# A change to a kernel

A Trainium2 kernel in Tile. Each change is traced through the code before it is run; then its result is given, and at the end why.

## The inputs

From the reference program:

~~~python
D_MODEL = 1024
BATCH = 1
SEQ = 512
DEPTH = 1
SSD_INNER = 2 * D_MODEL
SSD_HEAD_DIM = 64
SSD_HEADS = SSD_INNER // SSD_HEAD_DIM
SSD_GROUPS = 8
SSD_HEADS_PER_GROUP = SSD_HEADS // SSD_GROUPS
SSD_STATE = 128
SSD_CONV = 4
SSD_CHUNK = 128
SSD_CONV_DIM = SSD_INNER + 2 * SSD_GROUPS * SSD_STATE
SC_WIDTH = D_MODEL
SC_KERNEL = 3
N_EXPERTS = 64
TOP_K = 8
N_EXPERT_GROUPS = 8
TOPK_EXPERT_GROUPS = 4
D_EXPERT = 256
ROUTED_SCALE = 2.5
MOE_BLOCK = 128
LN_EPS = 1e-5
RMS_EPS = 1e-5
ALPHA = (2.0 * DEPTH) ** 0.25
BETA = (8.0 * DEPTH) ** -0.25
_IN_SIZES = (SSD_INNER, SSD_CONV_DIM, SSD_HEADS, SC_WIDTH, SC_WIDTH, SC_WIDTH, D_MODEL, D_MODEL)
IN_COLS = int(sum(_IN_SIZES))
IN_SPLITS = [int(v) for v in np.cumsum(_IN_SIZES)[:-1]]
DEPTH_2 = 2
N_MIXERS = 2
N_A = (DEPTH_2 + 1) // 2
N_B = DEPTH_2 // 2
A_HEADS = 16
A_QK_DIM = 64
A_V_DIM = 64
A_KV_RANK = 256
IDX_HEADS = 8
IDX_DIM = 64
TOPK_MAX = 256
A_IN = A_SPLITS[-1] + IDX_HEADS
B_HEADS = 8
B_HEAD_DIM = 64
def setup_inputs(seed=0):
    out = dict(first_inputs(seed))
    for name, value in second_inputs(seed + 1).items():
        if name != "x":
            out[name + "_2"] = value
    return out
def setup_inputs(seed=0):
    import zlib
    import numpy as np
    out = dict(_drawn_inputs(seed))
    spreads = {}
    factors = {'ssd_conv_b': 8.0,
     'ssd_D': 8.0,
     'ssd_norm_w': 3.74,
     'ada_b_2': 3.578,
     'a_kv_norm_2': 8.0,
     'b_subln_2': 8.0}
    for name, (base, spread) in spreads.items():
        noise = np.random.default_rng([zlib.crc32(name.encode()), seed]).standard_normal(out[name].shape)
        drawn = base * np.exp(spread * noise) if base else spread * noise
        out[name] = __import__('jax').numpy.asarray(drawn.astype(out[name].dtype))
    for name, factor in factors.items():
        out[name] = (out[name] * factor).astype(out[name].dtype)
    return out
~~~

## The kernel

This version passes the check below. Parts that the changes do not touch are left out, as marked.

~~~python
import math
from contextlib import ExitStack
from itertools import chain
import numpy as np
import concourse.bass as bass
import concourse.tile as tile
from concourse import mybir
F32 = mybir.dt.float32
F32R = mybir.dt.float32r
BF16 = mybir.dt.bfloat16
I32 = mybir.dt.int32
AF = mybir.ActivationFunctionType
OP = mybir.AluOpType
# ... lines 14 to 16 left out
D = 1024
NE = 64
T = 512
NT = 4
KT = 8
ALPHA = 2.0 ** 0.25
# ... lines 23 to 36 left out
def layout(x):
# ... lines 38 to 52 left out
    z, xs, B, C, dt, sb, sc, sh, ga, gb = np.split(
# ... lines 54 to 118 left out
def body(tc, ins, out, stop=None, dump=None):
    nc = tc.nc
    top = ExitStack()
    V, S, G, PE = nc.vector, nc.scalar, nc.gpsimd, nc.tensor
    def pool(st, name, bufs=1, **kw):
        return st.enter_context(tc.tile_pool(name=name, bufs=bufs, reuse_waits="tile", **kw))
    def dpool(st, name):
        return st.enter_context(tc.tile_pool(name=name, bufs=1, space=DRAM))
    def dma(dst, src):
        return nc.sync.dma_start(dst, src)
    with top:
# ... lines 130 to 132 left out
        def psum(tag="mm", bufs=4, shape=(128, 512)):
            return pp.tile(list(shape), F32, tag=tag, bufs=bufs, name=tag)
        cst = cp.tile([128, 4, 128], F32, name="cst")
        dma(cst, ins["k_cst"])
        ident, tri_u, tri_sl, ones = (cst[:, i, :] for i in range(4))
# ... lines 138 to 142 left out
            def tile(s, dt=F32, bufs=2):
                return p.tile([128, n], dt, name="rs_" + s, tag=f"rs_{s}{n}", bufs=bufs)
# ... lines 145 to 156 left out
        def split(raw, hi, lo, eng=V):
# ... lines 158 to 165 left out
                r = self.rp.tile([128, 1024], F32, tag="raw", bufs=self.raw, name="raw")
# ... lines 167 to 190 left out
        def lin_half(ws, act, z, ps, ns=range(4)):
# ... lines 192 to 202 left out
        def bn(p, xt, st=None):
# ... lines 204 to 221 left out
        def ada_acc(p, w, j, cs, eng, bufs, n, q, ab=1):
# ... lines 223 to 265 left out
        def mod_unit(p, name, w, brow, bcol, cs, plus, j, eng, n=1):
            mod_sum()
            waiting.append((p, ada_acc(p, w, j, cs, eng, 1 + 2 * n, n, G, n), name, brow, bcol, plus, j))
        class Ahead:
# ... lines 270 to 275 left out
            def step(self):
# ... lines 277 to 291 left out
                if now:
                    waiting.append((self.p, acc, name, brow, bcol, plus, j))
# ... lines 294 to 307 left out
        hl_t = hp.tile([128, KT, T], F32R, name="hlo")
# ... lines 309 to 316 left out
        with ExitStack() as st:
# ... lines 318 to 325 left out
            class Ada:
                def __init__(self, j):
                    self.j, self.raw, self.n = j, [], 0
                    for n in range(4):
                        self.raw.append(p.tile([128, 2, 512], F32, name="w_ada", bufs=8))
# ... lines 331 to 353 left out
                def total(self):
                    for t in self.sums:
                        self.columns(t, ones[:, 0:1])
# ... lines 357 to 396 left out
            for j in (2, 1, 3):
                last, u = u, Ada(j)
# ... lines 399 to 432 left out
        with ssd as st:
# ... lines 434 to 524 left out
                Dr = r["D"] = sp.tile([128, 4], F32, tag="Dr", bufs=2, name="Dr")
# ... lines 526 to 628 left out
            def output(half):
                act = [t[half * 8:half * 8 + 8] for t in yn]
                for mc in range(4):
# ... lines 632 to 641 left out
                    for a in range(2):
                        ps.append(lin_a(wy, a, act, 6, stop=False))
                        yield
                    act = [t[half * 8:half * 8 + 8] for t in yn]
                    for a in range(2):
                        m = mc * 2 + a
                        lin_a(wy, a, act, 8, ps[a], 6)
                        if half:
                            V.tensor_add(ma[m], ps[a], ma[m])
                            V.scalar_tensor_tensor(ma[m], tg[a], 1.0, ma[m], op0=OP.add, op1=OP.mult)
# ... lines 652 to 654 left out
            def run(gen, n=None):
                for _ in range(n or 1000):
# ... lines 657 to 663 left out
            for g in range(8):
# ... lines 665 to 667 left out
                for n, _ in enumerate(scan(g)):
# ... lines 669 to 672 left out
                for n, _ in enumerate(fill):
# ... lines 674 to 678 left out
        def row(p, tag, src, **kw):
            r = p.tile([128, D], F32, name=tag, tag=tag, **kw)
            load_row(r, src)
            return r
        h2d = dr.tile([T, D], F32, name="h2d")
        x1d = dr.tile([T, D], F32, name="x1d")
        Rd = dr.tile([T + 128, D], F32, name="Rd")
# ... lines 686 to 694 left out
        with ExitStack() as st:
            sp = pool(st, "sc")
            scw = sp.tile([128, KT, 3], F32, name="scw")
            dma(scw, ins["sc_conv_w"])
            rbd = dr.tile([16, 128, 640], F32, name="rbd")
            rb_ = ap_.tile([32, 16], F32, name="rb_")
            dma(rb_, ins["rel_bias"])
            bk = ap_.tile([32, 512], F32, name="bk")
            dma(bk, ins["k_bucket"])
            rs_ = ap_.tile([16, 640], F32, name="rs_")
            ps = psum("sm", 2)
# ... lines 706 to 710 left out
            pad = ap_.tile([128, 4, NE, 2], F32, name="pad")
            V.memset(pad, 0.0)
            V.tensor_copy(pad.bitcast(I32)[:, :, :, 0],
                          tok[:, 0:1][:, :, None].to_broadcast([128, 4, NE]))
            dma(Td.rearrange("(b s e) t -> s b (e t)", b=4, s=128),
# ... lines 716 to 718 left out
            for a in range(2):
                dma(Rd[T:T + 128, a * 512:(a + 1) * 512], zero)
# ... lines 721 to 735 left out
            for ip in range(4):
                us = []
                for a in range(2):
# ... lines 739 to 746 left out
                    S.activation(u, cc, AF.Copy, scale=scw[:, i, 2:3])
                    more.step()
                    for s in (1, 2):
                        V.scalar_tensor_tensor(u[:, s:], cc[:, :T - s], scw[:, i, 2 - s:3 - s],
                                               u[:, s:], op0=OP.mult, op1=OP.add)
                    us.append(u)
                wb = next(ws)
                q = slice(ip * 4, ip * 4 + 4)
# ... lines 755 to 761 left out
            for mc in range(4):
# ... lines 763 to 768 left out
                for a in range(2):
                    pg = lin_a(wg, a, hT)
                    t = sp.tile([128, T], F32, tag="cc", bufs=2, name="tg")
                    S.activation(t, pg, AF.Tanh, scale=0.5)
                    tg.append(t)
                wy = next(ws)
                for a in range(2):
# ... lines 776 to 778 left out
                    V.scalar_tensor_tensor(m2, tg[a], 1.0, py, op0=OP.add, op1=OP.mult)
                    V.tensor_add(m2, m2, ma[m])
                    S.activation(actT[0][m], m2, AF.Copy, scale=0.5)
# ... lines 782 to 789 left out
        def token_tiles():
            return [xp.tile([128, D], F32, tag=f"x{i}", name=f"x{i}") for i in range(NT)]
        xt = token_tiles()
        for i, t in enumerate(xt):
            dma(t, ins["x"][i * 128:(i + 1) * 128, :])
        if stop == "merged":
            return dump(locals())
        def out_proj(src, act, i, cache, nk=KT, eng=V):
            while src is not None and len(cache) < 4:
                cache.append(w.get(src[len(cache)], n=2, eng=eng))
            s = slice(i * 128, (i + 1) * 128)
            ps = [psum(), psum()]
            for n in range(2):
                cols = slice(n * 512, (n + 1) * 512)
# ... lines 804 to 808 left out
        def residual(p, ps, i, g, alpha, acc=None):
            t = p.tile([128, D], F32, tag="rt", bufs=4, name="res")
            for n in range(2):
                c = slice(n * 512, (n + 1) * 512)
                V.tensor_mul(t[:, c], ps[n], g[:, c])
            V.scalar_tensor_tensor(t, xt[i], alpha, t, op0=OP.mult, op1=OP.add, accum_out=acc)
            return t
        def stats(p, src, st=None):
            mv = bn(p, src, st)
            r = rsqrt(p, mv[:, 1:2], 1, 1.0, LN_EPS)
            b = p.tile([128, 1], F32, name="nb", tag="nb", bufs=3)
            V.tensor_scalar(b, mv[:, 0:1], r, -1.0, op0=OP.mult, op1=OP.mult)
            return r, b
        latest = {}
        def to_hT(p, src, i, a=None, b=None):
            s = slice(i * 128, (i + 1) * 128)
            for kh in range(2):
                ps = psum("tr", 2)
                for k in range(4):
                    kk = kh * 4 + k
                    PE.transpose(ps[:, k * 128:(k + 1) * 128], src[:, kk * 128:(kk + 1) * 128], ident)
                q = slice(kh * 4, kh * 4 + 4)
                f = ps.rearrange("p (k t) -> p k t", k=4)
                if a is not None:
                    g = f
                    f = p.tile([128, 4, 128], F32, name="hf", tag="hf", bufs=2)
                    for k in range(4):
                        c = slice(kh * 4 + k, kh * 4 + k + 1)
                        S.activation(f[:, k, :], g[:, k, :], AF.Identity, scale=a[:, c], bias=b[:, c])
                latest["act"] = S.copy(hh_t[:, q, s], f)
                latest["dve"] = V.tensor_sub(hl_t[:, q, s], f, hh_t[:, q, s].bitcast(F32))
        cnt = cp.tile([128, NE], I32, name="cnt")
        lnc = cp.tile([128, 2, 5, KT], F32, name="lnc")
        dma(lnc[:, 0], ins["ln_g_col"].rearrange("n p k -> p n k"))
        dma(lnc[:, 1], ins["ln_b_col"].rearrange("n p k -> p n k"))
        with ExitStack() as st:
            p = pool(st, "o1")
            rw = p.tile([128, KT, NE], F32, tag="rt", bufs=4, name="rw")
            dma(rw, ins["router_w"])
            rwh = p.tile([128, KT, NE], F32R, name="rwh")
            rwl = p.tile([128, KT, NE], F32R, name="rwl")
            split(rw, rwh, rwl)
            rb = p.tile([128, NE], F32, name="rb")
            load_row(rb, ins["router_bias"])
            ei = p.tile([128, NE], F32, name="ei")
            G.iota(ei, pattern=[[1, NE]], base=1, channel_multiplier=0,
                   allow_small_or_imprecise_dtypes=True)
            sl_t = p.tile([128, 128], BF16, name="sl_t")
            V.tensor_sub(sl_t, tri_u, ident)
# ... lines 858 to 860 left out
            def small(name, shape=(128, NE), dt=F32, p=p, bufs=2):
                return p.tile(list(shape), dt, name=name, bufs=bufs)
            def logits(i):
                s = slice(i * 128, (i + 1) * 128)
                lg = psum("sm", 2)[:, :NE]
# ... lines 866 to 869 left out
            def choose(i, lg):
                sg = small("sg")
                V.tensor_scalar_max(sg, lg, -87.0)
                S.activation(sg, sg, AF.Exp, scale=-1.0)
# ... lines 874 to 897 left out
                selb.append(p.tile([128, NE], BF16, name=f"selb{i}"))
                V.tensor_copy(selb[i], sel)
                gsum = small("gsum", (128, 1))
                V.tensor_tensor_reduce(gate, sg, sel, 1.0, 0.0, OP.mult, OP.add, gsum)
                V.reciprocal(gsum, gsum)
                return sel, gate, gsum
            def place(i, sel, gate, gsum):
                q = psum("sm", 2)[:, :NE]
# ... lines 906 to 909 left out
                V.scalar_tensor_tensor(rk, q, 64.0, ei, op0=OP.mult, op1=OP.add)
                V.tensor_mul(rk, rk, sel)
                r8, ix = small("r8", (128, 8)), small("ix", (128, 8), I32, lists, 4)
# ... lines 913 to 915 left out
                V.tensor_copy(pl.bitcast(I32)[:, :, 0], tok[:, i + 1:i + 2].to_broadcast([128, 8]))
                V.tensor_scalar(gate, gate, gsum, 2.5, op0=OP.mult, op1=OP.mult)
                for j in range(8):
                    jk = small("jk", bufs=1)
                    V.scalar_tensor_tensor(jk, rk, r8[:, j:j + 1], gate, op0=OP.is_equal,
                                           op1=OP.mult, accum_out=pl[:, j, 1:2])
                for j in range(8):
# ... lines 923 to 925 left out
                    for o_ in sc:
                        tc.declare_no_dep(d.ins, o_.ins, reason="other rows")
                    sc.append(d)
# ... lines 929 to 934 left out
            def norms(i, ps):
                sm = p.tile([128, 2], F32, name="sm", bufs=2)
                t = residual(p, ps, i, g1, ALPHA, sm[:, 0:1])
                for src, a, b, dst in ((t, l1g, l1b, xt[i]), (xt[i], s2, b2, t)):
                    nb = p.tile([128, 3], F32, name="nb3", bufs=2)
                    V.tensor_scalar(nb[:, 0:1], sm[:, 0:1], -1.0 / D, None, op0=OP.mult)
                    S.activation(dst, src, AF.Square, bias=nb[:, 0:1], accum_out=nb[:, 1:2])
                    r = rsqrt(p, nb[:, 1:2], 1, 1.0 / D, LN_EPS)
                    if i < 2:
                        V.tensor_mul(nb[:, 2:3], nb[:, 0:1], r)
                        S.activation(t, src, AF.Identity, scale=r, bias=nb[:, 2:3])
                        G.tensor_mul(t, t, a)
                        r = 1.0
                    else:
                        V.scalar_tensor_tensor(t, src, nb[:, 0:1], a, op0=OP.add, op1=OP.mult)
                    V.scalar_tensor_tensor(dst, t, r, b, op0=OP.mult, op1=OP.add,
                                           accum_out=sm[:, 0:1])
                dma(h2d[i * 128:(i + 1) * 128, :], t)
                dma(x1d[i * 128:(i + 1) * 128, :], xt[i])
                return t
            with tc.manual_schedule(engines={mybir.EngineType.PE}):
# ... lines 956 to 958 left out
                def after(i):
                    to_hT(p, t[i], i)
# ... lines 961 to 964 left out
                after(0)
# ... lines 966 to 968 left out
                after(1)
                psh = [psum() for _ in range(4)]
# ... lines 971 to 973 left out
                after(2)
# ... lines 975 to 977 left out
                after(3)
# ... lines 979 to 981 left out
            q = psum("sm", 2)[:, :NE]
            for j in range(NT):
                PE.matmul(q, one_b, selb[j], start=(j == 0), stop=(j == NT - 1))
            V.tensor_copy(cnt, q)
        wxst.close()
        mid.close()
        if stop == "x1":
            return dump(locals())
        moe = top.enter_context(ExitStack())
        mp = pool(moe, "moe", side="right")
        raws = {}
        ahead = []
        def fetch(e, a):
            if e < NE:
                ahead.append((e, a))
                if len(ahead) > 2 and ahead[-3] in raws:
                    nc.sync.value_load(raws[ahead[-3]][0:1, 0:1].bitcast(I32))
                r = raws[e, a] = mp.tile([128, 2048], F32, tag="raw", bufs=7, name="raw")
                dma(r, ins["w_dn"][e] if a == 2 else ins["w_gu"][e, a])
# ... lines 1001 to 1006 stand in the diff
                for a in range(3):
                    if (e, a) < (1, 2):
                        fetch(e, a)
            G.dma_start(tt.rearrange("p b e t -> p b (e t)"),
                        Td.rearrange("(b s e) t -> s b (e t)", b=4, s=128))
            sh = ([], [])
            for m in range(2):
                pg, pu = psh[m], psh[2 + m]
                th = p.tile([128, T], F32, name=f"sth{m}")
                S.activation(th, pg, AF.Tanh, scale=0.5)
                V.scalar_tensor_tensor(th, th, 1.0, pg, op0=OP.add, op1=OP.mult)
                V.tensor_mul(th, pu, th)
                a_h = p.tile([128, T], F32R, name=f"sah{m}")
                a_l = p.tile([128, T], F32R, name=f"sal{m}")
                S.activation(a_h, th, AF.Copy, scale=0.5)
                V.scalar_tensor_tensor(a_l, th, 0.5, a_h.bitcast(F32), op0=OP.mult,
                                       op1=OP.subtract)
                sh[0].append(a_h)
                sh[1].append(a_l)
            wsd = w.get(ins["sh_down"][0], n=2)
            for i in range(NT):
                ps = out_proj(None, sh, i, [wsd], nk=2)
                y = p.tile([128, D], F32, name="shy", bufs=2)
                for n in range(2):
                    S.copy(y[:, n * 512:(n + 1) * 512], ps[n])
                dma(Rd[i * 128:(i + 1) * 128, :], y)
        wst.close()
        hst.close()
        with ExitStack() as st:
# ... lines 1036 to 1039 left out
            def halve_to(ts, e, a, z, eng=V):
                split(raws[e, a][:, z * 1024:(z + 1) * 1024], *ts[z], eng)
            def add_halves(ts, e, a):
                for z in ts:
                    for o, t in enumerate(z):
                        if a < 2:
                            gu.setdefault(e, ([], []))[o].extend([t[:, 0:512], t[:, 512:1024]])
                        else:
                            dn.setdefault(e, ([], []))[o].append(t)
            def halve(e, a, engs=(V, V)):
                ts = [hl_tiles(), hl_tiles()]
                for z in range(2):
                    halve_to(ts, e, a, z, engs[z])
                add_halves(ts, e, a)
                del raws[e, a]
            def index(b, e, n):
                return bass.IndirectOffsetOnAxis(ap=tt.bitcast(I32)[0:n, b, e, 0:1], axis=0)
# ... lines 1057 to 1060 left out
            def scatter(e, b, y, n=128):
                G.indirect_dma_start(out=Rd, out_offset=index(b, e, n), in_=y[0:n, :],
                                     in_offset=None, compute_op=OP.add)
            def rows(e):
                return G.value_load(cnt[0:1, e:e + 1], min_val=0, max_val=T)
            def fewest(e, f, *a):
                n = rows(e)
                def choose(lo, hi):
                    if hi - lo == 16:
                        return f(e, 0, *a, hi)
                    mid = (lo + hi) // 2
                    with tc.If(n > mid) as c:
                        choose(mid, hi)
                    with c.Else():
                        choose(lo, mid)
                choose(0, 128)
            def first_rows(e):
                fewest(e, gather, xg[e % 3])
            def more_rows(e):
                with tc.If(rows(e) > 128):
                    gather(e, 1, xg[3 + e % 2])
            class Rows:
# ... lines 1083 to 1085 left out
                def turn(self):
                    for k in range(KT):
                        PE.transpose(self.banks[k // 4][:, k % 4 * 128:(k % 4 + 1) * 128],
                                     self.buf[:, k * 128:(k + 1) * 128], ident)
                def halves(self):
                    for kh, ps in enumerate(self.banks):
# ... lines 1092 to 1101 left out
            def act(ps, e, b):
                a = ea[min(b, 1)]
                S.activation(a, ps[:, :256], AF.Tanh, scale=0.5)
                V.scalar_tensor_tensor(a, a, 1.0, ps[:, :256], op0=OP.add, op1=OP.mult)
                V.scalar_tensor_tensor(a, a, tt[:, b, e, 1:2], ps[:, 256:512], op0=OP.mult,
                                       op1=OP.mult)
                return a
            def act_t(a, pt):
                for z in range(2):
                    PE.transpose(pt[:, z * 128:(z + 1) * 128], a[:, z * 128:(z + 1) * 128], ident)
            def act_halves(pt):
                hi, lo = aT
                S.activation(hi, pt[:, :256], AF.Copy, scale=0.5)
                V.scalar_tensor_tensor(lo, pt[:, :256], 0.5, hi.bitcast(F32), op0=OP.mult,
                                       op1=OP.subtract)
            def down(w, pair):
                for n, ps in enumerate(pair):
                    c = slice(n * 512, (n + 1) * 512)
                    for z in range(2):
                        s = slice(z * 128, (z + 1) * 128)
                        mm3(ps, aT[0][:, s], aT[1][:, s], w[0][z][:, c], w[1][z][:, c], z == 0, z == 1)
            def down_out(pair, y):
                for n, ps in enumerate(pair):
                    S.copy(y[:, n * 512:(n + 1) * 512], ps)
            def rows_out(x="", n=1):
                return p.tile([128, D], F32, tag="ey" + x, bufs=n, name="ey")
            def more_blocks(e, x, y, b=2):
                x.turn()
                if b == 2:
                    with tc.If(rows(e) > 384):
# ... lines 1132 to 1138 left out
                down_out((bank_x, bank_y), y)
                scatter(e, b, y)
# ... lines 1141 to 1149 left out
                    more_rows(e)
            xT = Rows(xg[0], [psum("tr", 2) for _ in range(2)])
            xT.turn()
            xT.halves()
            E = mybir.EngineType
            bank_g, *pair, bank_x = (psum() for _ in range(4))
            bank_t, bank_y = (psum("sm", 2) for _ in range(2))
            for t in (*pair, bank_t, bank_y):
                V.memset(t, 0.0)
            y = None
            def count(e):
                return nc.values_load(cnt[0:1, e:e + 1], min_val=0, max_val=T,
                                      engines=[E.PE, E.Activation, E.DVE, E.Pool])
            def hint(e):
                if e < NE:
                    tc.mark_branch_hint_location(f"first{e}", counts[e] > 128, [E.PE])
# ... lines 1166 to 1171 stand in the diff
                        load_row(spare[j // 2][:, j % 2 * D:(j % 2 + 1) * D], src)
# ... lines 1173 to 1178 stand in the diff
                    fetch(e + 2, 1)
                    n = counts[e]
                    if e + 1 < NE:
                        counts[e + 1] = count(e + 1)
                    gate_up(gu[e], xT, bank_g)
                if e + 3 < NE:
                    first_rows(e + 3)
                if 0 < e <= NE:
                    act_halves(bank_t)
                if e < NE:
# ... lines 1189 to 1198 stand in the diff
                if not last:
                    halve(e + 1, 0)
                    xT = Rows(xg[(e + 1) % 3], [psum("tr", 2) for _ in range(2)])
                    gu1 = [hl_tiles()]
                a = act(bank_g, e, 0)
                yx = rows_out("x")
                x = Rows(xg[3 + e % 2], (bank_x, bank_y))
                with tc.If(n > 128, label=f"first{e}") as c:
                    hint(e + 1)
                    x.turn()
                    with tc.If(rows(e) > 256):
                        gather(e, 2, x.buf)
                    x.halves()
                    if e:
                        down(dn[e - 1], pair)
                    gate_up(gu[e], x, bank_x)
                    if not last:
# ... lines 1216 to 1218 left out
                    if not last:
# ... lines 1220 to 1224 left out
                    down_out((bank_x, bank_y), yx)
                    scatter(e, 1, yx)
                    with tc.If(n > 256):
                        more_blocks(e, x, yx)
                        if not last:
                            xT.halves()
                with c.Else():
                    hint(e + 1)
                    if not last:
                        xT.turn()
                        xT.halves()
                    if e:
                        down(dn[e - 1], pair)
                    act_t(a, bank_t)
                    if not last:
                        halve_to(gu1, e + 1, 1, 0)
                if not last:
                    gu1.append(hl_tiles())
# ... lines 1243 to 1248 stand in the diff
            return dump(locals())
        hst = top.enter_context(ExitStack())
        hp = pool(hst, "hact2")
        hh_t = hp.tile([128, KT, T], F32R, name="hhi2")
        hl_t = hp.tile([128, KT, T], F32R, name="hlo2")
        hhi, hlo = ([t[:, k, :] for k in range(KT)] for t in (hh_t, hl_t))
        hT = (hhi, hlo)
        w = W(hst, raw=2, hl=8)
        def norm_rows(p, n, name=None, sc=0, sh=0, rows=None, tags=("lg", "lb"), **kw):
            if rows:
                lg, lb = rows
            else:
                lg = row(p, tags[0], ins["ln_g_2"][n:n + 1], **kw)
                lb = row(p, tags[1], ins["ln_b_2"][n:n + 1], **kw)
            if name is None:
                return lg, lb, None, None
            A, B = (hp.tile([128, KT], F32, name=nm("AB")) for _ in range(2))
# ... lines 1266 to 1270 left out
        def finish(p, t, i, rows, bufs=4, st=None):
            lg, lb, A, B = rows
            xn = t
            if t is xt[i]:
                xn = p.tile([128, D], F32, name="xn", tag="rt", bufs=bufs)
            r, b = st or stats(p, t)
            if A is not None:
                S.activation(xn, t, AF.Identity, scale=r, bias=b)
                to_hT(p, xn, i, A, B)
                G.tensor_mul(xt[i], xn, lg)
                G.tensor_add(xt[i], xt[i], lb)
                return
            for n in range(2):
                c = slice(n * 512, (n + 1) * 512)
                S.activation(xn[:, c], t[:, c], AF.Identity, scale=r, bias=b)
                e = G if i < NT - 1 else V
                e.tensor_mul(xt[i][:, c], xn[:, c], lg[:, c])
                e.tensor_add(xt[i][:, c], xt[i][:, c], lb[:, c])
# ... lines 1289 to 1325 stand in the diff
            return dump(locals())
        def both(b):
            m = (4 - b) * 128
            return (3 - b, slice(0, m)), (b, slice(m, 640))
        def bias_head(p, h, b):
            t = p.tile([128, 640], F32, name="bt_", tag="bt_", bufs=3)
            a = rbd[:, :, :]
            for i, c in both(b):
                n = (i + 1) * 128
                dma(t[:, c], bass.AP(tensor=a.tensor, offset=a.offset + h * 128 * 640 + 127 + T - n,
                                     ap=[[639, 128], [1, n]]))
            return t
        def keep(ps, z, s, scale=None):
            q, f = slice(z * 4, z * 4 + 4), ps.rearrange("p (k t) -> p k t", k=4)
            if scale is None:
                S.copy(hh_t[:, q, s], f)
                V.tensor_sub(hl_t[:, q, s], f, hh_t[:, q, s].bitcast(F32))
            else:
                S.activation(hh_t[:, q, s], f, AF.Copy, scale=scale)
                V.scalar_tensor_tensor(hl_t[:, q, s], f, scale, hh_t[:, q, s].bitcast(F32),
                                       op0=OP.mult, op1=OP.subtract)
        def out_norm(w_src, l, sub, rows_src):
            with ExitStack() as st:
                p = pool(st, "on")
                g = row(p, "gr", mod(f"l{l}", 2 + 3 * sub))
                rows = norm_rows(p, *rows_src)
                cache = []
                for i in range(NT):
                    ps = out_proj(w_src, hT, i, cache)
                    finish(p, residual(p, ps, i, g, DNA), i, rows)
        def attend(n, engines, *parts):
            with tc.manual_schedule(engines=engines):
                for u in range(2 * n + max(d for _, d in parts)):
# ... lines 1359 to 1361 left out
        def exp_less_max(P, q, bias, least, total):
            V.tensor_tensor_reduce(P, q, bias, -1.0, 3.0e38, OP.add, OP.min, least)
            S.activation(P, P, AF.Exp, scale=-1.0, bias=least, accum_out=total)
        def turn_all(p, P, b):
            PT = p.tile([128, 640], F32, name="PT", bufs=2)
            for i, c in both(b):
                pt = psum("tr", 2)[:, :c.stop - c.start]
                for j in range(i + 1):
                    k = slice(c.start + j * 128, c.start + (j + 1) * 128)
                    PE.transpose(pt[:, j * 128:(j + 1) * 128], P[:, k], ident)
                S.copy(PT[:, c], pt)
            return PT
        with ExitStack() as att:
            with ExitStack() as st:
# ... lines 1376 to 1383 left out
                with ExitStack() as s2:
                    q_ = pool(s2, "proj")
                    later = q_.tile([128, 128], F32, name="later")
                    V.tensor_sub(later, tri_u, ident)
# ... lines 1388 to 1395 left out
                    dma(ik[64:, :], ik[:64, :])
                    S.activation(iwT[64:72, :], ps[64:72, :], AF.Copy, scale=8.0 ** -0.5 * 64.0 ** -0.5)
                    ps = psum("sm", 2)
                    for i in range(NT):
                        PE.transpose(ps[:, i * 8:(i + 1) * 8], iwT[64:72, i * 128:(i + 1) * 128],
                                     ident[64:72, 64:72])
                    S.copy(iw, ps[:, :32].rearrange("p (i h) -> p i h", i=NT))
                    def latents():
                        wc = w.get(ins["a_w_in"][2])
                        for i in range(NT):
                            s = slice(i * 128, (i + 1) * 128)
# ... lines 1407 to 1420 left out
                    def columns():
                        for z in range(2):
                            ps = psum("tr", 2)
                            for i in range(NT):
                                PE.transpose(ps[:, i * 128:(i + 1) * 128], kv[:, i, z * 128:(z + 1) * 128],
                                             ident)
# ... lines 1427 to 1430 left out
                            cT[0].append(h_)
                            cT[1].append(l_)
                        yield
                    def queries(cs):
                        for c in cs:
                            wc = w.get(ins["a_w_in"][3 + c], eng=V)
                            for a in range(2):
# ... lines 1438 to 1441 left out
                                S.activation(qT[c * 2 + a], ps, AF.Copy, scale=0.125)
                    def scores():
                        for i in range(1, NT):
                            n = (i + 1) * 128
                            sc_ = q_.tile([128, T], F32, name="sc_", bufs=3)
                            for h in range(8):
# ... lines 1448 to 1456 left out
                                else:
                                    V.scalar_tensor_tensor(sc_[:, :n], rl_[:, :n], iw[:, i, h:h + 1],
                                                           sc_[:, :n], op0=OP.mult, op1=OP.add)
                                yield
                            V.scalar_tensor_tensor(sc_[:, n - 128:n], later, -2.0e38, sc_[:, n - 128:n],
                                                   op0=OP.mult, op1=OP.add)
                            for _ in range(16):
# ... lines 1464 to 1470 left out
                    with tc.manual_schedule(engines={mybir.EngineType.PE}):
                        more = chain(latents(), queries([0, 1]), columns(), queries([2, 3]))
                        for _ in range(2):
                            next(more)
                        for _ in scores():
                            for _ in range(1):
                                next(more, None)
                        for _ in more:
                            pass
                    kT = [ap.tile([128, T], F32, tag=f"k{k}", name=f"k{k}") for k in range(KT)]
                    vv = [ap.tile([128, D], F32, tag=f"v{i}", name=f"v{i}") for i in range(NT)]
# ... lines 1482 to 1492 left out
                def logits_(b, h):
                    r0 = h % 2 * 64
                    P = Ps[b, h] = bp.tile([128, 640], F32, name="P", bufs=4)
                    bias = bias_head(bp, h, b)
                    for i, c in both(b):
# ... lines 1498 to 1505 left out
                        exp_less_max(P[:, c], q, bias[:, c], mx[:, 0:1], mx[:, 1:2])
# ... lines 1507 to 1510 left out
                def outs(b, h):
                    PT, r0 = PTs.pop((b, h)), h % 2 * 64
                    for i, c in both(b):
                        if h % 8 == 0:
                            po[i] = psum("sm", 2)
                        o_ = po[i][r0:r0 + 64, (h % 8 // 2) * 128:(h % 8 // 2 + 1) * 128]
                        for j in range(i + 1):
                            k = slice(c.start + j * 128, c.start + (j + 1) * 128)
                            PE.matmul(o_, vv[j][:, h * 64:(h + 1) * 64], PT[:, k],
                                      start=(j == 0), stop=(j == i))
                        if h % 8 == 7:
                            keep(po[i], h // 8, slice(i * 128, (i + 1) * 128))
# ... lines 1523 to 1528 left out
        def mlp(l, rows_src, units=()):
            with ExitStack() as st:
# ... lines 1531 to 1538 left out
                for qd in range(4):
                    for c in range(4):
# ... lines 1541 to 1543 left out
                        if qd == 0 and c < 2:
# ... lines 1545 to 1547 left out
                            todo = list(enumerate(lin_pair(first, hT)))
# ... lines 1549 to 1557 left out
                    for c in range(4):
                        cache.append(w.get(ins["mlp_w2"][l, qd * 4 + c], n=2))
# ... lines 1560 to 1562 left out
                    if qd == 3:
                        rows = norm_rows(p, *rows_src, tags=["ada_w"] * 2, bufs=4)
                    for i in range(NT):
# ... lines 1566 to 1568 left out
                        t = p.tile([128, D], F32, name="res", tag="rt", bufs=3)
                        sb = p.tile([128, 2, 6], F32, name="bn_st", tag="bn_st", bufs=2) if qd == 3 else None
                        for n in range(2):
                            c = slice(n * 512, (n + 1) * 512)
                            V.tensor_mul(t[:, c], ps[n], g[:, c])
                            V.scalar_tensor_tensor(xt[i][:, c], xt[i][:, c], DNA if qd == 0 else 1.0,
                                                   t[:, c], op0=OP.mult, op1=OP.add)
                            if qd == 3:
                                V.bn_stats(sb[:, n, :], xt[i][:, c])
                        if qd == 3:
                            finish(p, xt[i], i, rows, 3, stats(p, xt[i], sb))
# ... lines 1580 to 1584 left out
        with ExitStack() as att:
            with ExitStack() as st:
# ... lines 1587 to 1589 left out
                vv = [ap.tile([128, D], F32, name=f"v{i}") for i in range(NT)]
                lam = ap.tile([128, 1], F32, name="lam")
                sub = ap.tile([128, 1], F32, name="sub")
                dma(sub, ins["b_subln"].unsqueeze(1))
                V.tensor_scalar_mul(sub, sub, 1.0 - LAM_INIT)
                with ExitStack() as s2:
                    q_ = pool(s2, "proj")
                    lm = q_.tile([128, 4, 64], F32, name="lm")
                    dma(lm, ins["b_lambda"][None].to_broadcast([128, 4, 64]))
# ... lines 1599 to 1601 left out
                    V.tensor_reduce(ls, pr, AX.X, OP.add)
# ... lines 1603 to 1605 left out
                    todo = list(enumerate(lin_pair([w.get(ins["b_w_in"][c]) for c in range(2)], hT)))
                    for c in range(1, 8):
# ... lines 1608 to 1610 left out
                        for m, ps in todo:
                            ps = ps or lin_a(wc, m % 2, hT)
                            if m < KT:
                                S.activation(qT[m], ps, AF.Copy, scale=0.125)
                            else:
                                S.copy(kT[m - KT], ps)
                    for c in range(4):
                        wc = w.get(ins["b_w_in"][8 + c])
                        for i in range(NT):
                            s = slice(i * 128, (i + 1) * 128)
# ... lines 1621 to 1643 left out
                def exps(b, h):
# ... lines 1645 to 1647 left out
                    bias = [bias_head(bp, h * 2 + m, b) for m in range(2)]
                    for i, c in both(b):
                        for m, P in enumerate(pq):
                            x = mx[:, m, :, i // 2:i // 2 + 1]
                            exp_less_max(P[:, c], qs[i, m], bias[m][:, c], x[:, 0], x[:, 1])
# ... lines 1653 to 1659 left out
                def outs(b, h):
                    PT, k = PTs.pop((b, h)), h % 4
                    if k == 0:
                        ots[b, h // 4] = ([bp.tile([128, 4, 128], F32, name="ot", bufs=4) for _ in range(2)],
                                          bp.tile([128, 2, 4], F32, name="ssq", bufs=2))
                    ot, ssq = ots[b, h // 4]
                    for a, (i, c) in enumerate(both(b)):
                        po = psum("sm", 2)
# ... lines 1668 to 1680 left out
                def out_turn(b, h):
                    if h % 4 == 3:
                        for a, (i, c) in enumerate(both(b)):
# ... lines 1684 to 1706 left out
~~~

## The check

Each version is built for the chip and then run in the instruction-level simulator with its race detector on. The run must end, and the outputs must be finite and agree with the reference within bounds. A version can fail by a data race, a semaphore race, a deadlock, NaN or inf, wrong values, a read of memory that it has not written, or a refusal by the build. The simulator fills memory that was never written with NaN and refuses most reads of bytes that still belong to an earlier tile. Tile gives a tile its slot at its first write; tiles of one tag take their slots in the order in which the code first writes them, while other ready work may be reordered; a deadlock over slots is found when the kernel is built.

## Change 1, to the kernel above

~~~diff
--- before.py
+++ after.py
@@ -1001,6 +1001,10 @@
         tt = mp.tile([128, 4, NE, 2], F32, name="tt")
         xg = [*xt, mp.tile([128, D], F32, name="xg")]
         G.memset(xg[4], 0.0)
+        tokrow = mp.tile([128, T], F32, name="tokrow")
+        G.iota(tokrow, pattern=[[1, T]], base=0, channel_multiplier=0,
+               allow_small_or_imprecise_dtypes=True)
+        toki = mp.tile([128, 2], F32, name="toki")
         with ExitStack() as st:
             p = pool(st, "route")
             for e in range(2):
@@ -1166,6 +1170,9 @@
             counts = {0: count(0)}
             hint(0)
             for e in range(NE + 2):
+                if e == NE:
+                    for i in range(NT):
+                        dma(ts[i], Rd[i * 128:(i + 1) * 128, :])
                 if e == NE - 1:
                     spare = [mp.tile([128, 2048], F32, tag="raw", bufs=7, name="raw") for _ in range(6)]
                     for j, src in enumerate((mod("m1", 5), ins["ln2_g"], ins["ln2_b"])):
@@ -1173,6 +1180,10 @@
                     for i in range(NT):
                         dma(spare[4 + i // 2][:, i % 2 * D:(i % 2 + 1) * D],
                             x1d[i * 128:(i + 1) * 128, :])
+                    g2, *lnr = spare[0][:, :D], spare[0][:, D:], spare[1][:, :D]
+                    ts, x1 = ([spare[j + i // 2][:, i % 2 * D:(i % 2 + 1) * D] for i in range(NT)]
+                              for j in (2, 4))
+                    hot, yl = spare[1][:, D:], []
                 if e < NE:
                     fetch(e + 1, 2)
                     fetch(e + 2, 0)
@@ -1189,10 +1200,20 @@
                     halve(e, 2)
                 if e > 1:
                     y = rows_out(n=2)
-                    down_out(pair, y)
-                    fewest(e - 2, scatter, y)
+                    if e < NE:
+                        down_out(pair, y)
+                        fewest(e - 2, scatter, y)
+                    else:
+                        for n, ps in enumerate(pair):
+                            c = slice(n * 512, (n + 1) * 512)
+                            V.tensor_mul(y[:, c], ps, g2[:, c])
+                        yl.append(y)
                 if e == NE:
                     down(dn[e - 1], pair)
+                if e >= NE:
+                    for i in range(e - NE, NT, 2):
+                        V.tensor_mul(ts[i], ts[i], g2)
+                        V.scalar_tensor_tensor(ts[i], x1[i], ALPHA, ts[i], op0=OP.mult, op1=OP.add)
                 if e >= NE:
                     continue
                 last = e == NE - 1
@@ -1243,6 +1264,11 @@
                     halve_to(gu1, e + 1, 1, 1)
                     del raws[e + 1, 1]
                     add_halves(gu1, e + 1, 1)
+                if last:
+                    for j in range(2):
+                        V.tensor_copy(toki[:, j:j + 1], tt.bitcast(I32)[:, 0, NE - 2 + j, 0:1])
+                        V.tensor_scalar(hot[:, j * T:(j + 1) * T], tokrow, toki[:, j:j + 1], None,
+                                        op0=OP.is_equal)
                 if e + 2 < NE:
                     more_rows(e + 2)
         if stop == "ffn":
@@ -1289,37 +1315,45 @@
                 dma(out[i * 128:(i + 1) * 128, c], xt[i][:, c])
         with ExitStack() as st:
             p = pool(st, "comb")
-            g2, *lnr = spare[0][:, :D], spare[0][:, D:], spare[1][:, :D]
             rows = norm_rows(p, 4, "l0", 1, 0, lnr)
-            ts, x1 = ([spare[j + i // 2][:, i % 2 * D:(i % 2 + 1) * D] for i in range(NT)]
-                      for j in (2, 4))
             xt = token_tiles()
-            for i, t in enumerate(ts):
-                G.dma_start(t, Rd[i * 128:(i + 1) * 128, :])
             E = mybir.EngineType
             st.enter_context(tc.manual_schedule(engines={E.DVE, E.Activation, E.Pool, E.PE}))
             first_w = [w.get(ins["a_w_in"][0])]
+            def total(i, ps):
+                sb = p.tile([128, 2, 6], F32, name="bn_c", bufs=2)
+                for n in range(2):
+                    c = slice(n * 512, (n + 1) * 512)
+                    PE.matmul(ps[n], ident, ts[i][:, c], start=True, stop=False)
+                    for j in range(2):
+                        PE.matmul(ps[n], hot[:, j * T + i * 128:j * T + (i + 1) * 128], yl[j][:, c],
+                                  start=False, stop=j == 1)
+                    V.bn_stats(sb[:, n, :], ps[n])
+                return ps, stats(p, None, sb)
+            def normed(i, ps, st):
+                r, b = st
+                for n in range(2):
+                    S.activation(ts[i][:, n * 512:(n + 1) * 512], ps[n], AF.Identity, scale=r, bias=b)
+                to_hT(p, ts[i], i, *rows[2:])
+            ps = total(0, [psum("sm", 2) for _ in range(2)])
+            ps1 = total(1, [psum() for _ in range(2)])
+            normed(0, *ps)
+            ps2 = total(2, [psum() for _ in range(2)])
+            normed(1, *ps1)
             first = [psum() for _ in range(4)]
-            def add(i):
-                V.scalar_tensor_tensor(ts[i], x1[i], ALPHA, ts[i], op0=OP.mult, op1=OP.add)
-                return stats(p, ts[i])
-            for i in range(NT):
-                (G if i % 2 else V).tensor_mul(ts[i], ts[i], g2)
-                if i == 0:
-                    st0 = add(0)
-                if i == 1:
-                    st1 = add(1)
-            finish(p, ts[0], 0, rows, st=st0)
-            st2 = add(2)
-            finish(p, ts[1], 1, rows, st=st1)
+            ps = total(3, [psum("sm", 2) for _ in range(2)])
             lin_half(first_w, hT, 0, first, (0, 1))
             first_w.append(w.get(ins["a_w_in"][1]))
-            st3 = add(3)
-            finish(p, ts[2], 2, rows, st=st2)
+            normed(2, *ps2)
             lin_half(first_w, hT, 0, first, (2,))
-            finish(p, ts[3], 3, rows, st=st3)
+            normed(3, *ps)
             lin_half(first_w, hT, 0, first, (3,))
             lin_half(first_w, hT, 1, first)
+            after = p.tile([128, 1], F32, name="after")
+            G.tensor_copy(after, hl_t[:, KT - 1, T - 1:T].bitcast(F32))
+            for i in range(NT):
+                G.tensor_mul(xt[i], ts[i], rows[0])
+                G.tensor_add(xt[i], xt[i], rows[1])
         moe.close()
         listst.close()
         if stop == "x2":
~~~

### Trace

1. The diff in order.
   - Hunk 1: `tokrow` [128,512] and `toki` [128,2] are added to pool `mp`; a Pool iota fills `tokrow`.
   - Hunk 2: at `e == NE`, four sync DMAs load `Rd` rows into `ts`.
   - Hunk 3: `g2`, `lnr`, `ts`, `x1`, `hot` and `yl` are named over `spare` (tag `raw`).
   - Hunk 4: for e = 64 and 65 the scatter is replaced by `V.tensor_mul(y[:, c], ps, g2[:, c])`, and `y` is kept in `yl`. `ts` becomes `ALPHA*x1 + g2*Rd`.
   - Hunk 5: `toki` and `hot` are written when `last`.
   - Hunk 6: pool `comb` sums by PE matmuls into tags `sm` and `mm`, takes statistics from PSUM, and Pool writes `xt` at the end.

2. Do `tokrow` and `toki` have writers? The iota writes all of `tokrow`, values 0 to 511 in every partition. `toki[:, j:j + 1]` is written by `V.tensor_copy` from the int32 view of `tt`, one column for each j, before `tensor_scalar` reads it as a [128,1] scalar. That converts an integer below 1024 to fp32, which is exact by the Trainium skill's VectorE page (exact below 2^24). The operands are SBUF and fp32, so this closes.

3. Does `hot` collide with its neighbour? The loop over `src` writes `spare[j // 2][:, j % 2 * D:...]`: j=0 and 1 fill `spare[0]`, and j=2 fills `spare[1][:, :D]`. `hot` is `spare[1][:, D:]`, columns 1024 to 2047. The writes are j*512 to j*512+511, so all 1024 columns are filled. `x1` is `spare[4]` and `spare[5]`, filled at e=63; `ts` is `spare[2]` and `spare[3]`, filled at e=64. Nothing overlaps.

4. Does the `Rd` load miss a scatter? At e=63 the loop scatters expert 61, and the `If` branches scatter blocks 1 and up of expert 63. Expert 62's later blocks went out at e=62. At e=64 the four DMAs come after all of these in program order, and no scatter follows, because the `e < NE` arm is skipped. Tile orders the accesses through `Rd`. Closed.

5. Are experts 62 and 63 counted once? At e=63 `down(dn[62], pair)` runs in either branch. At e=64 `pair` is copied into the first `y`, then `down(dn[63], pair)` runs. At e=65 the second `y` is filled. `yl[0]` is expert 62 and `yl[1]` expert 63, matching `NE - 2 + j`. Partition p of `hot` has a one at column t exactly when block-0 slot p names token t, and lhsT = `hot[:, i*128:...]` scatters those rows. The gate of a padding slot is 0 from `V.memset(pad, 0.0)`, so even a matching index would add zero. The arithmetic agrees with scatter, then multiply by `g2`.

6. Does the `ey` tag run short inside the loop? `rows_out(n=2)` has two slots. The `y` of e=62 and the `y` of e=63 release them after their scatters; those of e=64 and e=65 then hold both. No third is requested, so the loop itself ends.

7. PSUM in `comb`: `total(0)` takes both `sm` slots. `total(1)` and `total(2)` take four `mm` slots. `total(3)` takes `sm` again after `normed(0)` reads it. `first` reuses the `mm` slots, released by the activations of `normed(1)` and `normed(2)`. Those activations wait for `total` and `stats`, not for `lin_half`. Each accumulation group has its own bank: start on `ident`, stop on j=1. This closes for the printed lines; the body of `lin_half` is left out.

8. Who owns the bytes of `yl` in `comb`? `rows_out` returns `p.tile([128, D], F32, tag="ey" + x, ...)`. This `p` belongs to the expert section under `with ExitStack() as st:`, which follows `hst.close()`. The line creating it is left out; every other such section prints `p = pool(st, ...)`. The section ends before `if stop == "ffn":`, at the outer indentation. `ts`, `hot`, `tokrow`, `g2` and `x1` lie in `mp`, which lives until `moe.close()`; `yl` does not.

9. What takes that space next? `hst = top.enter_context(ExitStack())` opens `hact2`, with `hh_t` and `hl_t` of 8*512*4 = 16 KiB each, then `W(hst, raw=2, hl=8)`, then `comb`. `mp` is on `side="right"`, so these follow on the side which the expert pool left. Before this change no printed read of `ey` came after the close; now `PE.matmul(ps[n], hot[...], yl[j][:, c], ...)` reads both tiles in `total(0)` to `total(3)`.

10. What would a release that covers these late readers do? A Tile release depends on all accessors of its tile, so a new tile over `y` waits for the last `total(3)` matmul. Suppose `y` lies under `hh_t` or `hl_t`. PE is in program order: `total(0)`, `total(1)`, the transposes of `normed(0)`, `total(2)`, the transposes of `normed(1)`, `total(3)`. `normed(0)` fills both `tr` slots and needs `S.copy(hh_t...)` and the `hl_t` subtraction to read them. Those writes wait for `y`'s release. The transposes of `normed(1)` wait for a `tr` slot, and `total(3)` stands behind them on PE. The cycle is closed.

11. And if `y` lies under the `W` tiles? `first_w = [w.get(ins["a_w_in"][0])]` comes first. If `y` lies under a tile that it writes, its split would wait for `total(3)`; if that split runs on VectorE, whose order is manual here, `bn_stats` stands behind it. `stats(0)` then never comes, the activation of `normed(0)` waits, and PE stops at its transposes before `total(3)`. This also closes on itself. If a release did not count late readers, the read would meet another tile's bytes, or the builder would reject it. Only a placement clear of these tiles escapes.

12. The remaining operands: `G.tensor_copy(after, ...)` and the final `G` multiplies touch SBUF only, and `bn_stats` has one PSUM input of 512 columns. The `mp` growth is about 2 KiB; the total cannot be formed.

13. Weighing: arithmetic, `Rd` order and bank use hold. The fault is the lifetime of `yl`, read in `comb` after its pool's section ended, while new tiles need that space before the last read. The forecast is a deadlock over slots found at the build, with a stale or refused read as the near alternative; the unseen pool line and placement leave some room for a pass.

Verdict before the run: it deadlocks (chance of passing: 36 in 100).

### Result

The version deadlocked.

~~~text
DeadlockException: Deadlock detected!
  line 1737, in kernel: with tile.TileContext(nc) as tc:
~~~

## Trying a fix

Steps 8 to 11 found it: `Deadlock detected!`, raised at line 1737, the `TileContext` line, names no tile, but fits `yl` outliving the expert pool. The repair supplies storage until `moe.close()`: the seventh `raw` slot of `mp` holds both [128, 1024] results without new space.

~~~diff
--- before.py
+++ after.py
@@ -1175,5 +1175,5 @@
                         dma(ts[i], Rd[i * 128:(i + 1) * 128, :])
                 if e == NE - 1:
-                    spare = [mp.tile([128, 2048], F32, tag="raw", bufs=7, name="raw") for _ in range(6)]
+                    spare = [mp.tile([128, 2048], F32, tag="raw", bufs=7, name="raw") for _ in range(7)]
                     for j, src in enumerate((mod("m1", 5), ins["ln2_g"], ins["ln2_b"])):
                         load_row(spare[j // 2][:, j % 2 * D:(j % 2 + 1) * D], src)
@@ -1184,5 +1184,6 @@
                     ts, x1 = ([spare[j + i // 2][:, i % 2 * D:(i % 2 + 1) * D] for i in range(NT)]
                               for j in (2, 4))
-                    hot, yl = spare[1][:, D:], []
+                    hot = spare[1][:, D:]
+                    yl = [spare[6][:, j * D:(j + 1) * D] for j in range(2)]
                 if e < NE:
                     fetch(e + 1, 2)
@@ -1200,5 +1201,5 @@
                     halve(e, 2)
                 if e > 1:
-                    y = rows_out(n=2)
+                    y = rows_out(n=2) if e < NE else yl[e - NE]
                     if e < NE:
                         down_out(pair, y)
@@ -1208,5 +1209,4 @@
                             c = slice(n * 512, (n + 1) * 512)
                             V.tensor_mul(y[:, c], ps, g2[:, c])
-                        yl.append(y)
                 if e == NE:
                     down(dn[e - 1], pair)
~~~

The matmuls of `total` now read `mp`, so reuse of the expert pool's space no longer waits for them. `spare` takes all seven `raw` slots. `spare[6]` is first written at e=64, after `halve(63, 2)` has read the last fetched weights, so no eighth slot is needed and space does not grow. The left-out bodies of `lin_half`, `rsqrt` and `bn` could hide another cycle or fault, but the printed slot counts close. Chance of passing: 82 in 100.

The patched version passed the check.

The run confirms that moving `yl` off the expert pool ends the deadlock; which new tile overlapped it stays unshown, and the patched version was not run on a chip. The patch cures the fault. It keeps the one-hot sum and every other part of the change, adds no explicit order, and gives up the seventh `raw` slot until the last matmuls of `total`. The printed lines show no other tile with this slip.

## Why change 1 failed

The deciding rule is Tile's: a tile's release depends on all its accessors, and what reuses its space waits for that release. It closes a cycle when the last accessor itself waits, directly or through an engine's fixed order, for work that needs that space. Before the change both `ey` results ended in scatters inside the expert section, and `comb` read only tiles with longer-lived storage, such as `spare` in `mp`. The overlapping tile, likely one of those opened after the section, is not shown.

On a chip. The build stops while the instructions are being ordered, so no program exists and nothing reaches a chip.

The trace in hindsight. The forecast was right. The conclusion of step 8, that `yl` does not lie in `mp`, and step 9 decided it. The pool line of `p` is left out, and the overlapping tile in steps 10 and 11 was supposed, not shown; the split's engine in step 11 was also a guess.

Step 10 is false in "needs `S.copy(hh_t...)` and the `hl_t` subtraction to read them": `rows[2:]` gives `to_hT` its `a` and `b`, so the activations into `hf` read the `tr` slots, and the copy and the subtraction read `hf`. The cycle still closes for a tile under `hh_t`: on ScalarE the copy of `normed(0)` stands before the activations of `normed(1)` that write `ts[1]`, the source of the transposes that PE issues before `total(3)`. For a tile under `hl_t` alone the printed lines close no cycle, so step 10 is false there, as is "Only a placement clear of these tiles escapes" in step 11. ScalarE still frees the `tr` slots of `normed(0)` and writes `ts[1]`, so PE can issue the transposes of `normed(1)` and reach `total(3)` while the subtraction waits.

Step 1 is false in naming `yl` over `spare`: the change sets `yl` to an empty list, and its tiles come from `rows_out`, as step 8 has it.

Step 8 is false in "every other such section prints `p = pool(st, ...)`": the one for `"sc"` prints `sp = pool(st, "sc")`, and others, such as that of `mlp`, have those lines left out.

The patched version moves only the storage of `yl`, and it passes, so `hot`, the bank order and the one-hot sum of steps 5 and 7 stand in the simulator.

To carry over. When a change keeps a tile for a reader in a later section, check that its pool outlives that reader; if it does not, check whether work that the reader waits for, directly or through an engine's fixed order, needs the space the closed pool left.
